# A change to a kernel

A Trainium2 kernel in Tile for eight cores. Each change is traced through the code before it is run; then its result is given, and at the end why.

## The inputs

From the reference program:

~~~python
D_MODEL = 1024
BATCH = 1
SEQ = 512
DEPTH = 1
DEC_BATCH = 1
DEC_SEQ = 1024
PAST_LEN = 128
GRID_W = 64
HEAD_DIM = 64
A_HEADS = 8
A_KV_HEADS = 2
A_GROUP = A_HEADS // A_KV_HEADS
B_HEADS = 8
NA_ROWS_MAX = 8
NA_COLS = 16
Q_BLOCK = 128
D_FF = 4 * D_MODEL
ROPE_THETA = 10000.0
ALPHA = (2 * DEPTH) ** 0.25
BETA = (8 * DEPTH) ** -0.25
EPS = 1e-6
A_Q = A_HEADS * HEAD_DIM
A_KV = A_KV_HEADS * HEAD_DIM
B_W = B_HEADS * HEAD_DIM
N_IN = A_Q + 2 * A_KV + 3 * B_W + 2 * D_MODEL
SPLIT_POINTS = [A_Q, A_Q + A_KV, A_Q + 2 * A_KV, A_Q + 2 * A_KV + B_W,
                A_Q + 2 * A_KV + 2 * B_W, A_Q + 2 * A_KV + 3 * B_W,
                A_Q + 2 * A_KV + 3 * B_W + D_MODEL]
RPB_R = 2 * NA_ROWS_MAX - 1
RPB_C = 2 * NA_COLS - 1
kernel_name = "hybrid_gqa_natten_deepnorm_encoder"
_drawn_inputs = setup_float32
def setup_float32(seed: int = 0) -> dict:
    key = jax.random.key(0)
    ks = jax.random.split(key, 20)
    f32 = jnp.float32
    nrm = lambda k, shape, s: jax.random.normal(k, shape, f32) * s
    return {
        "x_prompt": nrm(ks[0], (BATCH, SEQ, D_MODEL), 1.0),
        "x_sample": nrm(ks[1], (DEC_BATCH, DEC_SEQ, D_MODEL), 1.0),
        "c_prompt": nrm(ks[2], (BATCH, D_MODEL), 1.0),
        "c_sample": nrm(ks[3], (DEC_BATCH, D_MODEL), 1.0),
        "w_ada": nrm(ks[4], (DEPTH, D_MODEL, 6 * D_MODEL), 0.5 * D_MODEL ** -0.5),
        "b_ada": nrm(ks[5], (DEPTH, 6 * D_MODEL), 0.02),
        "w_in": nrm(ks[6], (DEPTH, D_MODEL, N_IN), D_MODEL ** -0.5),
        "q_norm_a": 1.0 + nrm(ks[7], (DEPTH, HEAD_DIM), 0.05),
        "k_norm_a": 1.0 + nrm(ks[8], (DEPTH, HEAD_DIM), 0.05),
        "rpb_b": nrm(ks[9], (DEPTH, B_HEADS, RPB_R, RPB_C), 0.1),
        "w_out_a": nrm(ks[10], (DEPTH, A_Q, D_MODEL), A_Q ** -0.5),
        "w_out_b": nrm(ks[11], (DEPTH, B_W, D_MODEL), B_W ** -0.5),
        "w_out": nrm(ks[12], (DEPTH, D_MODEL, D_MODEL), BETA * D_MODEL ** -0.5),
        "ln_mix_g": 1.0 + nrm(ks[13], (DEPTH, D_MODEL), 0.05),
        "ln_mix_b": nrm(ks[14], (DEPTH, D_MODEL), 0.02),
        "w_ff1": nrm(ks[15], (DEPTH, D_MODEL, D_FF), D_MODEL ** -0.5),
        "w_ff2": nrm(ks[16], (DEPTH, D_FF, D_MODEL), BETA * D_FF ** -0.5),
        "ln_ff_g": 1.0 + nrm(ks[17], (DEPTH, D_MODEL), 0.05),
        "ln_ff_b": nrm(ks[18], (DEPTH, D_MODEL), 0.02),
    }
def setup_float32(seed=0):
    import zlib
    import numpy as np
    out = dict(_drawn_inputs(seed))
    spreads = {}
    factors = {'q_norm_a': 8.0, 'k_norm_a': 8.0, 'rpb_b': 8.0, 'ln_mix_b': 2.807, 'ln_ff_b': 2.909}
    for name, (base, spread) in spreads.items():
        noise = np.random.default_rng([zlib.crc32(name.encode()), seed]).standard_normal(out[name].shape)
        drawn = base * np.exp(spread * noise) if base else spread * noise
        out[name] = __import__('jax').numpy.asarray(drawn.astype(out[name].dtype))
    for name, factor in factors.items():
        out[name] = (out[name] * factor).astype(out[name].dtype)
    return out
def setup_inputs():
    return {k: jnp.asarray(v).astype(jnp.bfloat16) for k, v in setup_float32(0).items()}
~~~

## The kernel

This version passes the check below.

~~~python
import numpy as np
import ml_dtypes
from concourse import mybir
import concourse.bass as bass
A = mybir.AluOpType
AF = mybir.ActivationFunctionType
AX = mybir.AxisListType.X
BF = mybir.dt.bfloat16
FH = mybir.dt.float16
F32 = mybir.dt.float32
W8 = ("core_a", "core_b", "hbm")
EPS = 1e-6
ALPHA = 2.0 ** 0.25
NEG = -1e30
def input_shard_spec():
    return {
        "x_sample": (None, W8, None),
        "x_prompt": (None, W8, None),
        "w_ada": (None, W8, None),
        "c_prompt": (None, W8),
        "c_sample": (None, W8),
        "rpb_b": (None, W8, None, None),
    }
def _consts():
    c = np.zeros((128, 832), np.float32)
    c[:, 0:128] = np.eye(128)
    for p in range(128):
        c[p, (128 if p < 64 else 704) + p % 64] = 1.0
        c[p, (192 if p < 64 else 768) + (p % 64 ^ 1)] = 1.0
        c[p, 256 + 64 * (p // 64):256 + 64 * (p // 64) + 64] = 1.0 / 64
    c[:, 384:512] = 1.0 / 1024
    for i in range(4):
        for dc in range(31):
            c[32 * i + dc, 512 + 78 + i - dc] = 1.0
    for q in range(64):
        cs = min(max(q - 8, 0), 48)
        m = np.full(64, NEG)
        m[cs:cs + 16] = 0.0
        c[q, 640:704] = m
        c[q + 64, 640:704] = m
    return c.astype(ml_dtypes.bfloat16)
def _rope():
    out = np.zeros((8, 128, 2, 192), np.float16)
    inv = 1.0 / (10000.0 ** (np.arange(16) * 2.0 / 32))
    for r in range(8):
        t = np.concatenate([np.arange(128) + 128 * r, np.arange(64) + 64 * r])
        ang = np.concatenate([(t // 64)[:, None] * inv[None], (t % 64)[:, None] * inv[None]], -1)
        for d in range(64):
            co, si = np.cos(ang[:, d // 2]), np.sin(ang[:, d // 2])
            for h in (0, 64):
                out[r, d + h, 0] = co
                out[r, d + h, 1] = si if d % 2 == 0 else -si
    return out
def kernel(tc, ins, outs):
    nc = tc.nc
    G = [list(range(8))]
    cst_d = nc.inline_tensor(_consts(), name="cst_d")
    rope_d = nc.inline_tensor(_rope(), name="rope_d")
    pid = nc.gpsimd.partition_id()
    V, S, P, T = nc.vector, nc.scalar, nc.gpsimd, nc.tensor
    with tc.sbuf_pool(name="sb", bufs=1) as sb, tc.psum_pool(name="pp", bufs=1) as pp, \
            tc.manual_schedule(engines={mybir.EngineType.SP}):
        def st(shape, dt, name, tag=None, bufs=1):
            return sb.tile(shape, dt, name=name, tag=tag or name, bufs=bufs)
        cnt = [0]
        PB = {"S": 3, "ST": 3, "O": 2}
        def ps(tag):
            cnt[0] += 1
            return pp.tile([128, 512], F32, name=f"ps{cnt[0]}", tag=tag, bufs=PB[tag])
        def mm(out, l, r, start=True, stop=True):
            return T.matmul(out, l, r, start=start, stop=stop, skip_group_check=True)
        rr = [0]
        def evac(out, in_, scale=None, eng=None):
            rr[0] += 1
            e = eng or ("act" if rr[0] % 2 else "dve")
            if e == "act":
                S.activation(out, in_, AF.Copy, scale=1.0 if scale is None else scale)
            elif scale is None:
                V.tensor_copy(out, in_)
            else:
                V.tensor_scalar(out=out, in0=in_, scalar1=float(scale), scalar2=None, op0=A.mult)
        eps = st([128, 1], F32, "eps")
        V.memset(eps[:], EPS)
        S.preload_act_table_set("natural_log_exp_and_others")
        wada1 = st([128, 4096], BF, "wada1", tag="w", bufs=12)
        wada2 = st([128, 4096], BF, "wada2", tag="w", bufs=12)
        cc_ = st([128, 2], BF, "cc_")
        xs = st([128, 1024], BF, "xs")
        xp = st([64, 1024], BF, "xp")
        cst = st([128, 832], BF, "cst")
        rope = st([128, 2, 192], FH, "rope")
        rows = st([50, 128], BF, "rows")
        rows2 = st([32, 128], BF, "rows2")
        rpb = st([16, 31], BF, "rpb")
        nc.sync.dma_start(out=cc_[:, 0:1], in_=ins["c_sample"][0].rearrange("(p o) -> p o", o=1))
        nc.scalar.dma_start(out=cc_[:, 1:2], in_=ins["c_prompt"][0].rearrange("(p o) -> p o", o=1))
        nc.sync.dma_start(out=xs[:], in_=ins["x_sample"][0])
        nc.scalar.dma_start(out=cst[:, 0:128], in_=cst_d[:, 0:128])
        nc.scalar.dma_start(out=wada1[:, 0:2048], in_=ins["w_ada"][0][:, 0:2048])
        nc.sync.dma_start(out=xp[:], in_=ins["x_prompt"][0])
        nc.sync.dma_start(out=rows[0:48], in_=ins["b_ada"][0].rearrange("(a b) -> a b", b=128))
        nc.scalar.dma_start(out=cst[:, 128:832], in_=cst_d[:, 128:832])
        nc.gpsimd.dma_start(out=rpb[0:15], in_=ins["rpb_b"][0, 0])
        nc.gpsimd.dma_start(out=rope[:], in_=rope_d[bass.ds(pid, 1)].rearrange("o p a b -> (o p) a b"))
        for i, nm in enumerate(["q_norm_a", "k_norm_a"]):
            nc.gpsimd.dma_start(out=rows[48 + i:49 + i].rearrange("p (j d) -> p j d", j=2),
                              in_=ins[nm][0:1].unsqueeze(1).to_broadcast([1, 2, 64]))
        ident = cst[:, 0:128]
        ones_d = cst[:, 384:512]
        NB = 12
        wch = {}
        pieces = []
        def wload(key, view, width=4096):
            t = sb.tile([128, 4096], BF, name=f"w_{key}", tag="w", bufs=NB)
            k = view.shape[1]
            n = view.shape[2]
            tv = t[:, 0:k * n].rearrange("p (k n) -> p k n", k=k)
            hk = k // 2
            for a, b in ((0, hk), (hk, k)):
                i = nc.sync.dma_start(out=tv[:, a:b], in_=view[:, a:b])
                if len(pieces) >= 2:
                    tc.add_manual_dep(i.ins, pieces[-2].ins.name,
                                      mybir.DependencyInfo(mybir.DependencyClass.Sync, mybir.DependencyReason.DATA),
                                      reason="")
                pieces.append(i)
            wch[key] = tv
        win_v = ins["w_in"][0].rearrange("(k p) n -> p k n", p=128)
        def load_win(j):
            wload(f"in{j}", win_v[:, :, 512 * j:min(4352, 512 * j + 512)])
        load_win(1)
        in1b = pieces[-1]
        load_win(0)
        load_win(2)
        load_win(3)
        load_win(4)
        load_win(5)
        nc.sync.dma_start(out=wada2[:], in_=ins["w_ada"][0][:, 2048:6144])
        XU = st([128, 2, 8, 192], BF, "XU")
        xT, uT = XU[:, 0], XU[:, 1]
        xa = st([128, 8, 192], BF, "xa")
        pcol = st([128, 50], F32, "pcol")
        gcol = st([128, 32], BF, "gcol")
        gcolf = st([128, 32], F32, "gcolf")
        BB = st([128, 960], BF, "BB")
        BU = st([128, 512], BF, "BU")
        raw = st([64, 15, 64], BF, "raw", tag="nb", bufs=2)
        rq = st([128, 2, 192], FH, "rq")
        rk = st([128, 2, 192], FH, "rk")
        bbv = BB[:].rearrange("p (r c) -> p r c", c=64)
        buv = BU[:].rearrange("p (r c) -> p r c", c=64)
        cf = st([128, 2], F32, "cf")
        ce = st([128, 2], F32, "ce")
        cs = st([128, 2], BF, "cs")
        ms1 = st([128, 32], F32, "ms1")
        md1 = st([128, 8, 32], F32, "md1")
        mod1 = st([128, 16, 2], F32, "mod1")
        rp4 = st([128, 64], BF, "rp4")
        P.memset(rp4[:], 0.0)
        def tr8(src, n, tag="S"):
            t = ps(tag)
            tb = t[:].bitcast(BF)
            for k in range(8):
                T.transpose(tb[:, n * k:n * k + n], src[0:n, 128 * k:128 * k + 128], ident[0:n, 0:n])
            return tb[:, 0:8 * n].rearrange("p (k n) -> p k n", k=8)
        wz = st([128, 512], BF, "wz", tag="npT", bufs=3)
        V.memset(wz[:], 0.0)
        def warm(n):
            t = ps("ST")
            for i in range(n):
                mm(t[:], wz[:, 0:128], wz[:])
        rawx = []
        def startup():
            S.activation(ce[:], cc_[:], AF.Exp, scale=-1.0)
            V.tensor_scalar(out=ce[:], in0=ce[:], scalar1=1.0, scalar2=None, op0=A.add)
            V.reciprocal(out=cf[:], in_=ce[:])
            V.tensor_tensor(out=cs[:], in0=cc_[:], in1=cf[:], op=A.mult)
            warm(10)
            m1 = ps("ST")
            for i in range(16):
                mm(m1[:, 2 * i:2 * i + 2], wada1[:, 128 * i:128 * i + 128], cs[:])
            bs = st([128, 2, 6], F32, "bs")
            mv = st([128, 2], F32, "mv")
            rs_ = st([128, 1], F32, "rs_")
            xhs = st([128, 1024], BF, "xhs")
            xhp = st([64, 1024], BF, "xhp")
            pst = st([64, 4], F32, "pst")
            for j in range(2):
                V.bn_stats(out=bs[:, j], in_=xs[:, 512 * j:512 * j + 512])
            V.bn_aggr(out=mv[:], in_=bs[:].rearrange("p a b -> p (a b)"))
            c1 = V.tensor_copy(ms1[:], m1[:, 0:32])
            tc.add_manual_dep(in1b.ins, c1.ins.name,
                              mybir.DependencyInfo(mybir.DependencyClass.Sync, mybir.DependencyReason.DATA), reason="")
            with tc.collective(replica_groups=G, shared_outs=[md1[:]], sems=1) as cc:
                inc = cc.remote_dma_broadcast_einops(md1[:], ms1[:], remote_sem=cc.sems[0], repeat="R p f -> S p R f")
                cc.wait_inc(cc.sems[0], inc, acquire=[md1[:]])
            S.activation(rs_[:], mv[:, 1:2], AF.Ln, bias=eps[:])
            S.activation(rs_[:], rs_[:], AF.Exp, scale=-0.5)
            S.activation(xhp[:], xp[:], AF.Identity, accum_out=pst[:, 0:1])
            V.tensor_scalar(out=xhs[:], in0=xs[:], scalar1=mv[:, 0:1], scalar2=rs_[:], op0=A.subtract, op1=A.mult)
            V.tensor_scalar(out=pst[:, 0:1], in0=pst[:, 0:1], scalar1=-1.0 / 1024, scalar2=None, op0=A.mult)
            S.activation(xhp[:], xp[:], AF.Square, bias=pst[:, 0:1], accum_out=pst[:, 1:2])
            S.activation(pst[:, 2:3], pst[:, 1:2], AF.Ln, scale=1.0 / 1024, bias=eps[0:64])
            S.activation(pst[:, 2:3], pst[:, 2:3], AF.Exp, scale=-0.5)
            warm(2)
            h = tr8(xhs, 128)
            V.tensor_copy(xT[:, :, 0:128], h)
            pc = ps("O")
            pcb = pc[:].bitcast(BF)
            T.transpose(pcb[:, 0:50], rows[0:50], ident[0:50, 0:50])
            V.tensor_copy(pcol[:], pcb[:, 0:50])
            V.tensor_scalar(out=pcol[:, 8:24], in0=pcol[:, 8:24], scalar1=1.0, scalar2=None, op0=A.add)
            V.tensor_scalar(out=pcol[:, 32:48], in0=pcol[:, 32:48], scalar1=1.0, scalar2=None, op0=A.add)
            V.tensor_scalar(out=xhp[:], in0=xp[:], scalar1=pst[:, 0:1], scalar2=pst[:, 2:3], op0=A.add, op1=A.mult)
            rx = tr8(xs, 128)
            h = tr8(xhp, 64)
            rxp = tr8(xp, 64)
            V.tensor_reduce(out=mod1[:], in_=md1[:].rearrange("p r (t c) -> p t c r", c=2), axis=AX, op=A.add)
            V.tensor_tensor(out=mod1[:], in0=mod1[:], in1=pcol[:, 0:16].unsqueeze(2).to_broadcast([128, 16, 2]), op=A.add)
            t = ps("O")
            T.transpose(t[:].bitcast(BF)[0:31, 0:15], rpb[0:15, 0:31], ident[0:15, 0:15])
            for k in range(8):
                V.tensor_scalar(out=uT[:, k, 0:128], in0=xT[:, k, 0:128], scalar1=mod1[:, 8 + k, 0:1],
                                scalar2=mod1[:, k, 0:1], op0=A.mult, op1=A.add)
                if k == 0:
                    V.tensor_copy(xT[:, :, 128:192], h)
                if k < 5:
                    S.activation(uT[:, k, 128:192], xT[:, k, 128:192], AF.Identity, scale=mod1[:, 8 + k, 1:2],
                                 bias=mod1[:, k, 1:2])
                else:
                    P.tensor_scalar(out=uT[:, k, 128:192], in0=xT[:, k, 128:192], scalar1=mod1[:, 8 + k, 1:2],
                                    scalar2=mod1[:, k, 1:2], op0=A.mult, op1=A.add)
            for i in range(4):
                V.tensor_copy(rp4[32 * i:32 * i + 31, 15 * i:15 * i + 15], t[:].bitcast(BF)[0:31, 0:15])
            rawx.extend((rx, rxp))
            V.tensor_scalar(out=rk[:], in0=rope[:], scalar1=pcol[:, 49:50], scalar2=None, op0=A.mult)
            V.tensor_scalar(out=rq[:], in0=rope[:], scalar1=pcol[:, 48:49], scalar2=0.125, op0=A.mult, op1=A.mult)
        def bias_mm():
            for hf in range(2):
                t = ps("O")
                for c in range(8):
                    c0 = 32 * hf + 4 * c
                    mm(t[0:64, 60 * c:60 * c + 60], cst[:, 512 + 63 - c0:512 + 127 - c0], rp4[:, 0:60])
                S.activation(raw[:, :, 32 * hf:32 * hf + 32], t[0:64, 0:480].rearrange("p (c r) -> p r c", r=15), AF.Copy)
        def bias_tables():
            mk = cst[0:64, 640:704].unsqueeze(1)
            V.tensor_tensor(out=bbv[0:64], in0=raw[:], in1=mk.to_broadcast([64, 15, 64]), op=A.add)
            V.tensor_copy(bbv[64:128, 1:15], bbv[0:64, 0:14])
            V.tensor_copy(buv[0:64], bbv[0:64, 3:11])
            V.tensor_copy(buv[64:128], bbv[0:64, 3:11])
        def gparams():
            pc = ps("O")
            pcb = pc[:].bitcast(BF)
            T.transpose(pcb[:, 0:32], rows2[0:32], ident[0:32, 0:32])
            S.activation(gcol[:], pcb[:, 0:32], AF.Copy)
            S.activation(gcolf[:], pcb[:, 0:32], AF.Copy)
        P.memset(BB[64:128, 0:64], 0.0)
        SQK = st([128, 2, 8, 192], FH, "SQK")
        sQA, sKA = SQK[0:64, 0], SQK[0:64, 1]
        sQB = st([128, 8, 192], BF, "sQB")
        sKB = st([128, 8, 192], BF, "sKB")
        sV = st([128, 8, 192], BF, "sV")
        qa_s = st([128, 1024], FH, "qa_s")
        qa_p = st([128, 512], FH, "qa_p")
        ka_s = st([128, 1024], FH, "ka_s")
        ka_p = st([128, 512], FH, "ka_p")
        for t_, v_ in ((qa_s, 0.0), (qa_p, 0.0), (ka_s, 256.0), (ka_p, 256.0)):
            V.memset(t_[64:128], v_)
        qb_s = st([128, 1024], BF, "qb_s")
        qb_p = st([128, 512], BF, "qb_p")
        kb_s = st([128, 1024], BF, "kb_s")
        kb_p = st([128, 512], BF, "kb_p")
        v_s = st([128, 1024], BF, "v_s", tag="xhp")
        v_p = st([128, 512], BF, "v_p")
        tg = st([128, 16, 192], BF, "tg")
        NM = st([128, 12, 65], FH, "NM")
        V.memset(NM[:], 0.0)
        mxs = st([128, 12, 2], F32, "mxs")
        oSA = st([128, 8, 64], BF, "oSA", tag="md1")
        oSB = st([128, 8, 64], BF, "oSB")
        oPA = st([64, 8, 64], BF, "oPA")
        oPB = st([64, 8, 64], BF, "oPB")
        rec = st([128, 12], F32, "rec")
        nbm = st([128, 12, 4], F32, "nbm")
        nbr = st([128, 12], F32, "nbr")
        VT = st([128, 19, 129], BF, "VT")
        P.memset(VT[:, :, 64:65], 1.0)
        oaP = st([64, 512], BF, "oaP")
        obP = st([64, 512], BF, "obP")
        pcy = [0]
        def proj(i, tag=None, t=None, k0=0, k1=8):
            if t is None:
                pcy[0] += 1
                t = ps(tag or ("ST", "ST", "ST", "S")[pcy[0] % 4])
            ch = wch[f"in{i // 4}"]
            c = (i % 4) * 128
            for k in range(k0, k1):
                mm(t[:, 0:192], ch[:, k, c:c + 128], uT[:, k], start=(k == 0), stop=(k == 7))
            return t
        rst = {}
        def ropeA(i):
            t = proj(i)
            sq = st([128, 192], BF, f"sq{i}", tag="sq", bufs=2)
            S.activation(sq[:], t[:, 0:192], AF.Square)
            rst[i] = [t, sq]
        def ropeB(i):
            t, sq = rst[i]
            r = ps("O")
            mm(r[:, 0:192], cst[:, 256:384], sq[:])
            rl = st([128, 192], F32, f"rl{i}", tag="rl", bufs=2)
            S.activation(rl[:], r[:, 0:192], AF.Ln, bias=eps[:])
            S.activation(rl[:], rl[:], AF.Exp, scale=-0.5)
            qn = st([128, 192], FH, f"qn{i}", tag="qn", bufs=2)
            V.tensor_tensor(out=qn[:], in0=t[:, 0:192], in1=rl[:], op=A.mult)
            ab = st([128, 2, 192], FH, f"ab{i}", tag="ab", bufs=2)
            tab = rk if i == 4 else rq
            V.tensor_tensor(out=ab[:], in0=qn[:].unsqueeze(1).to_broadcast([128, 2, 192]), in1=tab[:], op=A.mult)
            rst[i] = ab
        def ropeC(i):
            ab = rst[i]
            o = [ps("S"), ps("S")]
            for m_, st_ in ((0, True), (1, False)):
                for h in range(2):
                    c_ = (128, 704)[h] + 64 * m_
                    mm(o[h][0:64, 0:192], cst[:, c_:c_ + 64], ab[:, m_], start=st_, stop=not st_)
            for h in range(2):
                if i == 4:
                    evac(sKA[:, 4 * h], o[h][0:64, 0:192], eng="act")
                    V.tensor_copy(sKA[:, 4 * h + 1:4 * h + 4], sKA[:, 4 * h].unsqueeze(1).to_broadcast([64, 3, 192]))
                else:
                    evac(sQA[:, 2 * i + h], o[h][0:64, 0:192], eng=("act", "dve")[h])
        def bproj(j):
            dst, b, scale = (sQB, 6, 0.125) if j < 4 else (sKB, 10, None)
            t = proj(b + j % 4)
            e = ("act", "dve")[j % 2]
            evac(dst[64:128, 2 * (j % 4)], t[0:64, 0:192], scale, eng=e)
            evac(dst[64:128, 2 * (j % 4) + 1], t[64:128, 0:192], scale, eng=e)
        def vproj(j):
            if j == 0:
                t = proj(5)
                for g_ in range(2):
                    evac(sV[0:64, 4 * g_], t[64 * g_:64 * g_ + 64, 0:192], eng="act")
                    V.tensor_copy(sV[0:64, 4 * g_ + 1:4 * g_ + 4], sV[0:64, 4 * g_].unsqueeze(1).to_broadcast([64, 3, 192]))
            else:
                t = proj(13 + j)
                for g_ in range(2):
                    evac(sV[64:128, 2 * (j - 1) + g_], t[64 * g_:64 * g_ + 64, 0:192], eng=("act", "dve")[j % 2])
        def a2a(pairs):
            outs_ = [d for d, _ in pairs]
            with tc.collective(replica_groups=G, shared_outs=outs_, sems=len(pairs)) as cc:
                incs = []
                for i, (d, s_) in enumerate(pairs):
                    incs.append(cc.remote_dma_broadcast_einops(d, s_, remote_sem=cc.sems[i], rearrange="R p S f -> S p R f"))
                for i, (d, s_) in enumerate(pairs):
                    cc.wait_inc(cc.sems[i], incs[i], acquire=[d])
        def r8(ap):
            return ap.rearrange("p (r f) -> p r f", r=8)
        KD = {"p": (qa_p, ka_p, qb_p, kb_p, 4, 8), "s": (qa_s, ka_s, qb_s, kb_s, 8, 0)}
        def gS(kind, t, j):
            q, k, _, _, nkt, b = KD[kind]
            ix = b + t
            s_ = ps("S")
            mm(s_[:], q[:, 128 * t:128 * t + 128], k[:, 512 * j:512 * j + 512])
            V.tensor_reduce(out=mxs[:, ix, j:j + 1], in_=s_[:], axis=AX, op=A.max)
            if kind == "s" and j == 1:
                V.tensor_tensor(out=mxs[:, ix, 0:1], in0=mxs[:, ix, 0:1], in1=mxs[:, ix, 1:2], op=A.max)
            if kind == "p" or j == 1:
                V.tensor_scalar(out=NM[:, ix, 64:65], in0=mxs[:, ix, 0:1], scalar1=-1.0 / 256, scalar2=None, op0=A.mult)
        def gN(kind, h):
            q, b = KD[kind][0], KD[kind][5]
            t = ps("O")
            for j in range(4):
                mm(t[0:65, 128 * j:128 * j + 128], NM[:, b + 4 * h + j], ident)
            S.activation(q[64:65, 512 * h:512 * h + 512], t[64:65, :], AF.Copy)
        pts = {}
        def gT(kind, h, j):
            q, k = KD[kind][0:2]
            if j == 0:
                pts[kind, h] = st([128, 8, 512], BF, f"pt{kind}{h}", tag="pt", bufs=2)
            s_ = ps("ST")
            mm(s_[:], k[:, 128 * j:128 * j + 128], q[:, 512 * h:512 * h + 512])
            S.activation(pts[kind, h][:, j], s_[:], AF.Exp)
        def o_dst(sd, pd, kind, t):
            if kind == "s":
                return [(slice(0, 128), sd[:, t])]
            return [(slice(0, 64), pd[:, 2 * t]), (slice(64, 128), pd[:, 2 * t + 1])]
        gpo = {}
        def gPV(kind, h, t):
            nkt, b = KD[kind][4:6]
            pt = pts[kind, h]
            if t == 0:
                gpo[kind, h] = ps("O")
            o = gpo[kind, h]
            for j in range(nkt):
                mm(o[:, 65 * t:65 * t + 65], pt[:, j, 128 * t:128 * t + 128], VT[:, b + j, 0:65], start=(j == 0), stop=(j == nkt - 1))
            if t == 3:
                ix = b + 4 * h
                ov = o[:, 0:260].rearrange("p (t d) -> p t d", t=4)
                V.reciprocal(out=rec[:, ix:ix + 4], in_=ov[:, :, 64])
                if kind == "s":
                    V.tensor_tensor(out=oSA[:, 4 * h:4 * h + 4], in0=ov[:, :, 0:64],
                                    in1=rec[:, ix:ix + 4].unsqueeze(2).to_broadcast([128, 4, 64]), op=A.mult)
                else:
                    pv = oPA[:].rearrange("p (t o) d -> p o t d", o=2)
                    for o_ in range(2):
                        sl = slice(64 * o_, 64 * o_ + 64)
                        V.tensor_tensor(out=pv[:, o_], in0=ov[sl, :, 0:64],
                                        in1=rec[sl, ix:ix + 4].unsqueeze(2).to_broadcast([64, 4, 64]), op=A.mult)
        def vtrans(n0):
            if n0 < 12:
                src, o0 = (v_s, 0) if n0 < 8 else (v_p, 8)
                t = ps("O")
                tb = t[:].bitcast(BF)
                for j in range(4):
                    c = 128 * (n0 - o0 + j)
                    T.transpose(tb[:, 128 * j:128 * j + 128], src[:, c:c + 128], ident)
                sv = tb[:, 0:512].rearrange("p (j d) -> p j d", j=4)
                S.activation(VT[:, n0:n0 + 4, 0:64], sv[:, :, 0:64], AF.Copy)
                S.activation(VT[:, n0:n0 + 4, 65:129], sv[:, :, 64:128], AF.Copy)
            else:
                t = ps("O")
                tb = t[:].bitcast(BF)
                for j in range(7):
                    T.transpose(tb[:, 128 * j:128 * j + 128], v_s[:, 64 + 128 * j:192 + 128 * j], ident)
                S.activation(VT[:, 12:19, 65:129], tb[:, 0:896].rearrange("p (j d) -> p j d", j=7)[:, :, 64:128], AF.Copy)
        def nprep0():
            V.memset(qb_s[0:64], 0.0)
            V.memset(qb_p[0:64], 0.0)
            V.memset(kb_p[0:64], 0.0)
            V.memset(kb_s[0:64, 960:1024], 0.0)
        def nprep():
            lo = qb_s[0:64].rearrange("p (t h c) -> p t h c", t=8, h=2)[:, 2:6, 1]
            hi = qb_s[64:128].rearrange("p (t h c) -> p t h c", t=8, h=2)[:, 2:6, 1]
            V.tensor_copy(lo, hi)
            V.memset(hi, 0.0)
            V.tensor_copy(kb_s[0:64, 0:960], kb_s[64:128, 64:1024])
        nst = {}
        def win(kind, t):
            r = 2 * t
            rows_ = 16 if kind == "s" else 8
            return r, min(max(r - 4, 0), rows_ - 8), min(max(r - 3, 0), rows_ - 8)
        def nS(kind, t):
            q, k, b = KD[kind][2], KD[kind][3], KD[kind][5]
            ix = b + t
            r, w0, w1 = win(kind, t)
            s_ = ps("S")
            mm(s_[:], q[:, 128 * t:128 * t + 128], k[:, 64 * w0:64 * w0 + 512])
            if w0 == w1:
                off = (w0 - r + 7) * 64
                bias = BB[:, off:off + 512]
            else:
                bias = BU[:]
            sb_ = st([128, 512], F32, f"nb{ix}", tag="nb", bufs=2)
            V.tensor_tensor_reduce(out=sb_[:], in0=s_[:], in1=bias, scale=1.0, scalar=NEG, op0=A.add, op1=A.max,
                                   accum_out=nbm[:, ix, 0:1])
            V.tensor_scalar(out=nbm[:, ix, 1:2], in0=nbm[:, ix, 0:1], scalar1=-1.0, scalar2=None, op0=A.mult)
            nst[ix] = sb_
        def nE(kind, t):
            ix = KD[kind][5] + t
            p_ = st([128, 512], BF, f"np{ix}", tag="np", bufs=4)
            S.activation(p_[:], nst[ix][:], AF.Exp, bias=nbm[:, ix, 1:2], accum_out=nbm[:, ix, 2:3])
            nst[ix] = p_
        def nT(kind, t):
            ix = KD[kind][5] + t
            tp_ = ps("O")
            tb = tp_[:].bitcast(BF)
            for j in range(4):
                T.transpose(tb[:, 128 * j:128 * j + 128], nst[ix][:, 128 * j:128 * j + 128], ident)
            pT = st([128, 512], BF, f"npT{ix}", tag="npT", bufs=3)
            evac(pT[:], tb[:, 0:512], eng=("act", "dve")[t % 2])
            nst[ix] = pT
        def nPV(kind, t):
            ix = KD[kind][5] + t
            o = ps("O")
            diff = win(kind, t)[1] != win(kind, t)[2]
            for u in range(2):
                r, w0, w1 = win(kind, t + u)
                pT = nst[ix + u]
                v0 = 8 if kind == "p" else w0 // 2
                for j in range(4):
                    if diff:
                        mm(o[:, 128 * u:128 * u + 128], pT[:, 128 * j:128 * j + 128], VT[:, v0 + j:v0 + j + 13:12, 65:129],
                           start=(j == 0), stop=(j == 3))
                    else:
                        mm(o[:, 128 * u:128 * u + 64], pT[:, 128 * j:128 * j + 128], VT[:, v0 + j, 65:129],
                           start=(j == 0), stop=(j == 3))
            V.reciprocal(out=nbr[:, ix:ix + 2], in_=nbm[:, ix:ix + 2, 2])
            rb = nbr[:, ix:ix + 2].unsqueeze(2)
            ov = o[:, 0:256].rearrange("p (t w d) -> p t w d", t=2, w=2)
            if kind == "s" and not diff:
                V.tensor_tensor(out=oSB[:, t:t + 2], in0=ov[:, :, 0], in1=rb.to_broadcast([128, 2, 64]), op=A.mult)
            else:
                for o_ in range(2):
                    sl = slice(64 * o_, 64 * o_ + 64)
                    if kind == "s":
                        d = oSB[sl, t:t + 2]
                    else:
                        d = oPB[:, 2 * t:2 * t + 4].rearrange("p (t o) d -> p o t d", o=2)[:, o_]
                    V.tensor_tensor(out=d, in0=ov[sl, :, o_ if diff else 0], in1=rb[sl].to_broadcast([64, 2, 64]), op=A.mult)
        ms2 = st([128, 64], F32, "ms2")
        md2 = st([128, 8, 64], F32, "md2", tag="xhs")
        mod2 = st([128, 32, 2], F32, "mod2")
        def mod2_send():
            m2 = ps("O")
            for i in range(32):
                mm(m2[:, 2 * i:2 * i + 2], wada2[:, 128 * i:128 * i + 128], cs[:])
            V.tensor_copy(ms2[:], m2[:, 0:64])
            with tc.collective(replica_groups=G, shared_outs=[md2[:]], sems=1) as cc:
                inc = cc.remote_dma_broadcast_einops(md2[:], ms2[:], remote_sem=cc.sems[0], repeat="R p f -> S p R f")
                cc.wait_inc(cc.sems[0], inc, acquire=[md2[:]])
        def mod2_recv():
            V.tensor_reduce(out=mod2[:], in_=md2[:].rearrange("p r (t c) -> p t c r", c=2), axis=AX, op=A.add)
            V.tensor_tensor(out=mod2[:], in0=mod2[:], in1=pcol[:, 16:48].unsqueeze(2).to_broadcast([128, 32, 2]), op=A.add)
            V.tensor_scalar(out=mod2[:, 0:8], in0=mod2[:, 0:8], scalar1=0.5, scalar2=None, op0=A.mult)
        gps = {}
        def gate(i, hf):
            if hf == 0:
                gps[i] = proj(18 + i, "ST", None, 0, 4)
            else:
                t = proj(18 + i, None, gps[i], 4, 8)
                S.activation(tg[:, i], t[:, 0:192], AF.Tanh, scale=0.5)
        def kview(w, r0, r1, c0, c1):
            return ins[w][0][r0:r1, c0:c1].rearrange("(k p) n -> p k n", p=128)
        for j in range(6, 9):
            load_win(j)
        for i, nm in enumerate(["ln_mix_g", "ln_mix_b", "ln_ff_g", "ln_ff_b"]):
            nc.sync.dma_start(out=rows2[8 * i:8 + 8 * i], in_=ins[nm][0].rearrange("(a b) -> a b", b=128))
        wload("oa", kview("w_out_a", 0, 512, 0, 1024))
        wload("ob", kview("w_out_b", 0, 512, 0, 1024))
        wload("wo0", kview("w_out", 0, 1024, 0, 512))
        wload("wo1", kview("w_out", 0, 1024, 512, 1024))
        slots = [[] for _ in range(44)]
        def at(i, f, *a):
            slots[i].append((f, a))
        D = [("g", "p", t, 0) for t in range(4)]
        g8 = [("g", "s", t, j) for t in range(8) for j in range(2)]
        n12 = [("n", "p", t) for t in range(4)] + [("n", "s", t) for t in range(8)]
        for h in range(2):
            for i in range(4):
                D += [g8[8 * h + 2 * i], n12[4 * h + i], g8[8 * h + 2 * i + 1]]
        D += n12[8:]
        for i in range(4):
            at(6 + i, gT, "p", 0, i)
        for j in range(8):
            at(18 + j, gT, "s", 0, j)
            at(30 + j, gT, "s", 1, j)
        at(5, gN, "p", 0)
        at(17, gN, "s", 0)
        at(29, gN, "s", 1)
        for i, d in enumerate(D):
            if d[0] == "g":
                at(i, gS, *d[1:])
            else:
                at(i, nS, *d[1:])
                at(i + 1, nE, *d[1:])
                at(max(i + 3, 13 + d[2] // 2 if d[1] == "p" else 0), nT, *d[1:])
                if d[2] % 2:
                    at(max(i + 4, 14 + d[2] // 2 if d[1] == "p" else 0), nPV, d[1], d[2] - 1)
        for i, t in enumerate((8, 0, 4, 12)):
            at(11 + i // 2, vtrans, t)
        for t in range(4):
            at(15, gPV, "p", 0, t)
            at(28, gPV, "s", 0, t)
            at(40, gPV, "s", 1, t)
        at(20, a2a, [(r8(oaP[:]), oPA[:]), (r8(obP[:]), oPB[:])])
        at(22, mod2_send)
        at(3, nprep)
        at(34, mod2_recv)
        at(28, gparams)
        fill = [(vproj, (j,)) for j in range(5)] + [(a2a, ([(r8(v_s[:]), sV[:, :, 0:128]), (r8(v_p[:]), sV[:, :, 128:192])],))]
        fill += [(gate, (i, hf)) for i in (0, 1, 2, 3, 8, 9, 10, 11, 4, 5, 6, 7, 12, 13, 14, 15) for hf in range(2)]
        with tc.manual_schedule(engines={mybir.EngineType.PE, mybir.EngineType.Activation, mybir.EngineType.DVE}):
            startup()
            with nc.named_scope("qkv"):
                ropeA(4)
                bproj(0)
                bproj(1)
                ropeB(4)
                S.activation(xa[:, :, 0:128], rawx[0], AF.Copy, scale=ALPHA)
                S.activation(xa[:, :, 128:192], rawx[1], AF.Copy, scale=ALPHA)
                vproj(0)
                ropeA(0)
                ropeA(1)
                ropeC(4)
                ropeB(0)
                ropeA(2)
                ropeB(1)
                ropeC(0)
                ropeA(3)
                ropeB(2)
                ropeC(1)
                bproj(2)
                ropeB(3)
                ropeC(2)
                bproj(3)
                bproj(4)
                ropeC(3)
                a2a([(r8(ka_s[0:64]), sKA[:, :, 0:128]), (r8(qa_s[0:64]), sQA[:, :, 0:128]),
                     (r8(ka_p[0:64]), sKA[:, :, 128:192]), (r8(qa_p[0:64]), sQA[:, :, 128:192])])
                bias_mm()
                nprep0()
                for j in range(5, 8):
                    bproj(j)
                bias_tables()
                a2a([(r8(qb_s[64:128]), sQB[64:128, :, 0:128]), (r8(kb_s[64:128]), sKB[64:128, :, 0:128]),
                     (r8(qb_p[64:128]), sQB[64:128, :, 128:192]), (r8(kb_p[64:128]), sKB[64:128, :, 128:192])])
                vproj(1)
                vproj(2)
            cyc = [0]
            dtags = ["S", "ST"]
            def dps():
                cyc[0] += 1
                return ps(dtags[cyc[0] % len(dtags)])
            GR = {"p": (128, 64, 1), "s": (0, 128, 0), "s0": (0, 64, 0), "s1": (64, 64, 0)}
            def gsl(grp):
                c0, n, ci = GR[grp]
                return slice(c0, c0 + n), n, ci
            mix = st([128, 8, 192], BF, "mix", tag="sV")
            OTp = st([128, 2, 4, 64], BF, "OTp", tag="sKB")
            def attn_out(grp, oa, ob):
                sl, n, ci = gsl(grp)
                opp, opt, wop = {}, {}, {}
                def ot(i, k):
                    if grp == "p":
                        return OTp[:, i, k]
                    return H_[i][:, 3072 + 128 * k:3200 + 128 * k]
                def tr():
                    for i, o in ((0, oa), (1, ob)):
                        t = dps()
                        tb = t[:].bitcast(BF)
                        for j in range(4):
                            T.transpose(tb[:, n * j:n * j + n], o[0:n, 128 * j:128 * j + 128], ident[0:n, 0:n])
                        d = OTp[:, i].rearrange("p k n -> p (k n)") if grp == "p" else H_[i][:, 3072:3584]
                        evac(d, tb[:, 0:4 * n], eng=("act", "dve")[i])
                def op(g4, i, j0, j1):
                    w = ("oa", "ob")[i]
                    if j0 == 0:
                        opp[i] = dps()
                    for j in range(j0, j1):
                        for k in range(4):
                            mm(opp[i][:, n * j:n * j + n], wch[w][:, k, 128 * (4 * g4 + j):128 * (4 * g4 + j) + 128], ot(i, k),
                               start=(k == 0), stop=(k == 3))
                    if j1 < 4:
                        return
                    tt = st([128, 512], BF, f"t{i}{grp}{g4}", tag=("np", "npT")[i], bufs=(4, 3)[i])
                    opt[i] = tt[:, 0:4 * n].rearrange("p (j n) -> p j n", j=4)
                    V.scalar_tensor_tensor(out=opt[i], in0=tg[:, 8 * i + 4 * g4:8 * i + 4 * g4 + 4, sl], scalar=1.0,
                                           in1=opp[i][:, 0:4 * n].rearrange("p (j n) -> p j n", j=4), op0=A.add, op1=A.mult)
                    if i:
                        V.tensor_tensor(out=mix[:, 4 * g4:4 * g4 + 4, sl], in0=opt[0], in1=opt[1], op=A.add)
                def wo(f, h):
                    if h == 0:
                        wop[f] = dps()
                    t = wop[f]
                    for k in range(4 * h, 4 * h + 4):
                        mm(t[:, 0:n], wch[f"wo{f // 4}"][:, k, 128 * (f % 4):128 * (f % 4) + 128], mix[:, k, sl], start=(k == 0), stop=(k == 7))
                    if h == 0:
                        return
                    V.scalar_tensor_tensor(out=Y1[:, f, 0, sl], in0=t[:, 0:n], scalar=mod2[:, f, ci:ci + 1], in1=xa[:, f, sl], op0=A.mult, op1=A.add)
                    if f % 2:
                        S.activation(Y1[:, f - 1:f + 1, 1, sl], Y1[:, f - 1:f + 1, 0, sl], AF.Square)
                    if f >= 4:
                        stat(grp, Y1, f - 4)
                def ws():
                    for k in range(4, 8):
                        stat(grp, Y1, k)
                ops = [lambda g4=g4, i=i, h=h: op(g4, i, 2 * h, 2 * h + 2) for g4 in range(2) for i in range(2) for h in range(2)]
                order = [(0, 0), (1, 0), (2, 0), (3, 0)]
                for f in range(8):
                    order.append((f, 1))
                    if f < 4:
                        order.append((f + 4, 0))
                return [tr] + ops, [lambda f=f, h=h: wo(f, h) for f, h in order], ws
            fill = fill[3:]
            p_ops, p_wo, p_tail = attn_out("p", oaP, obP)
            fill += [(f, ()) for f in p_ops]
            fi = 0
            for i, sl in enumerate(slots):
                n = 3 if i == 1 else 99 if i == 43 else 0 if i in (2, 5) else 1
                for _ in range(n):
                    if fi < len(fill):
                        f, a_ = fill[fi]
                        fi += 1
                        with nc.named_scope("F_" + f.__name__):
                            f(*a_)
                for f, a_ in sl:
                    with nc.named_scope(f.__name__):
                        f(*a_)
            oaS = st([128, 512], BF, "oaS", tag="qb_p")
            obS = st([128, 512], BF, "obS", tag="kb_p")
            with nc.named_scope("a2aOs"):
                a2a([(r8(oaS[:]), oSA[:]), (r8(obS[:]), oSB[:])])
            S.preload_act_table_set("natural_log_exp_and_others")
            for j in range(8):
                wload(f"f1{j}", kview("w_ff1", 0, 1024, 512 * j, 512 * j + 512))
            for j in range(8):
                wload(f"f2{j}", kview("w_ff2", 512 * j, 512 * j + 512, 0, 1024))
            H_ = [st([128, 4096], BF, f"H{i}", tag="pt", bufs=2) for i in range(2)]
            Hf = H_
            Hk = [h_[:, 0:3072].rearrange("p (k n) -> p k n", k=16) for h_ in Hf]
            Y1 = st([128, 8, 2, 192], BF, "Y1", tag="XU")
            X1 = st([128, 8, 2, 192], BF, "X1", tag="SQK")
            xn = st([128, 8, 192], BF, "xn")
            x1a = st([128, 8, 192], BF, "x1a", tag="sQB")
            u2 = st([128, 8, 192], BF, "u2", tag="sKB")
            m2b = st([128, 16, 2], BF, "m2b")
            def H(i, sl):
                return Hk[i // 16][:, i % 16, sl]
            stp = {}
            def stat(grp, y, k):
                sl, n, ci = gsl(grp)
                if k == 0:
                    stp[grp] = ps("O")
                mm(stp[grp][:, 0:2 * n], ones_d, y[:, k, :, sl], start=(k == 0), stop=(k == 7))
            def bn_(col, n):
                return col.unsqueeze(2).to_broadcast([128, 8, n])
            def ln_steps(grp, y, out, gcols, bcols, gf, bf_):
                sl, n, ci = gsl(grp)
                cnt[0] += 1
                u = cnt[0]
                mu = st([128, 128], BF, f"mu{u}", tag="mu", bufs=2)
                mf = st([128, 128], F32, f"mf{u}", tag="mf", bufs=1)
                va = st([128, 128], F32, f"va{u}", tag="va", bufs=2)
                rb = st([128, 128], BF, f"rb{u}", tag="rb", bufs=2)
                def s1():
                    t, t2 = stp[grp][:, 0:n], stp[grp][:, n:2 * n]
                    S.activation(mf[:, 0:n], t[:, 0:n], AF.Square)
                    V.tensor_copy(mu[:, 0:n], t[:, 0:n])
                    V.tensor_tensor(out=va[:, 0:n], in0=t2[:, 0:n], in1=mf[:, 0:n], op=A.subtract)
                def hv(h):
                    return slice(4 * h, 4 * h + 4)
                def b4(ap):
                    return ap[:, 0:n].unsqueeze(1).to_broadcast([128, 4, n])
                def s2(h):
                    if h == 0:
                        S.activation(va[:, 0:n], va[:, 0:n], AF.Ln, bias=eps[:])
                        S.activation(rb[:, 0:n], va[:, 0:n], AF.Exp, scale=-0.5)
                    V.tensor_tensor(out=xn[:, hv(h), sl], in0=y[:, hv(h), 0, sl], in1=b4(mu), op=A.subtract)
                def s3(h):
                    V.tensor_tensor(out=xn[:, hv(h), sl], in0=xn[:, hv(h), sl], in1=b4(rb), op=A.mult)
                def s4(h):
                    k = 3 + h
                    P.tensor_scalar(out=out[:, k, sl], in0=xn[:, k, sl], scalar1=gf[:, k:k + 1], scalar2=bf_[:, k:k + 1], op0=A.mult, op1=A.add)
                    for k in ((0, 1), (2,))[h]:
                        S.activation(out[:, k, sl], xn[:, k, sl], AF.Identity, scale=gf[:, k:k + 1], bias=bf_[:, k:k + 1])
                    if h == 0:
                        V.tensor_tensor(out=xn[:, 5:8, sl], in0=xn[:, 5:8, sl], in1=gcols[:, 5:8].unsqueeze(2).to_broadcast([128, 3, n]), op=A.mult)
                    else:
                        V.tensor_tensor(out=out[:, 5:8, sl], in0=xn[:, 5:8, sl], in1=bcols[:, 5:8].unsqueeze(2).to_broadcast([128, 3, n]), op=A.add)
                return [s1] + [lambda f=f, h=h: f(h) for f in (s2, s3, s4) for h in range(2)]
            def mid_steps(grp):
                sl, n, ci = gsl(grp)
                a_ = ln_steps(grp, Y1, X1[:, :, 0], gcol[:, 0:8], gcol[:, 8:16], gcolf[:, 0:8], gcolf[:, 8:16])
                def q(h):
                    if h == 0:
                        S.activation(X1[:, 0:4, 1, sl], X1[:, 0:4, 0, sl], AF.Square)
                    else:
                        V.tensor_tensor(out=X1[:, 4:8, 1, sl], in0=X1[:, 4:8, 0, sl], in1=X1[:, 4:8, 0, sl], op=A.mult)
                def m():
                    for k in range(8):
                        stat(grp, X1, k)
                b_ = ln_steps(grp, X1, u2, m2b[:, 8:16, ci], m2b[:, 0:8, ci], mod2[:, 16:24, ci], mod2[:, 8:16, ci])
                def xa1():
                    P.tensor_scalar(out=x1a[:, :, sl], in0=X1[:, :, 0, sl], scalar1=ALPHA, scalar2=None, op0=A.mult)
                return a_ + [lambda: q(0), lambda: q(1)] + [m] + b_ + [xa1]
            def ff1(grp):
                sl, n, ci = gsl(grp)
                gw = 256 // n
                t_ = [None]
                def t1(i):
                    if i % gw == 0:
                        t_[0] = dps()
                    t = t_[0]
                    o = i % gw
                    for k in range(8):
                        mm(t[:, n * o:n * o + n], wch[f"f1{i // 4}"][:, k, 128 * (i % 4):128 * (i % 4) + 128], u2[:, k, sl], start=(k == 0), stop=(k == 7))
                    if o < gw - 1:
                        return
                    rl = st([128, 256], BF, f"rl{grp}{i}", tag="rlu", bufs=3)
                    S.activation(rl[:, 0:gw * n], t[:, 0:gw * n], AF.Relu)
                    rv = rl[:, 0:gw * n].rearrange("p (g n) -> p g n", g=gw)
                    V.tensor_tensor(out=Hk[i // 16][:, i % 16 - gw + 1:i % 16 + 1, sl], in0=rv, in1=rv, op=A.mult)
                return [lambda i=i: t1(i) for i in range(32)]
            zz = st([128, 128], BF, "zz", tag="v_p")
            V.memset(zz[:], 0.0)
            hold = [None]
            def ff2a(f):
                if f == 0:
                    hold[0] = ps("O")
                    mm(hold[0][:], zz[:], wch["f20"][:, 0, 0:512], start=True, stop=False)
                for k in range(16):
                    mm(hold[0][:, 64 * f:64 * f + 64], wch[f"f2{k // 4}"][:, k % 4, 128 * f:128 * f + 128], H(k, gsl("p")[0]),
                       start=False, stop=False)
            def ff2(grp, row0, o_):
                sl, n, ci = gsl(grp)
                gi = ("p", "s0", "s1").index(grp)
                tt = [None]
                st8 = st([64, 8, 6], F32, f"st8{grp}", tag="st8", bufs=1)
                mv = st([64, 4], F32, f"fmv{grp}", tag="fmv", bufs=2)
                def tr(f):
                    if f == 0:
                        tt[0] = ps("ST")[:].bitcast(BF)
                    T.transpose(tt[0][:, 128 * f:128 * f + 128], Y2[:, gi, f], ident)
                    V.bn_stats(out=st8[:, f], in_=tt[0][0:64, 128 * f:128 * f + 128])
                def t1(f):
                    if grp == "p":
                        t, k0 = hold[0][:, 64 * f:64 * f + 64], 16
                    else:
                        t, k0 = dps(), 0
                    for k in range(k0, 32):
                        mm(t[:, 0:n], wch[f"f2{k // 4}"][:, k % 4, 128 * f:128 * f + 128], H(k, sl), start=(k == k0 and k0 == 0), stop=(k == 31))
                    V.scalar_tensor_tensor(out=Y2[:, gi, f, 0:64], in0=t[:, 0:n], scalar=mod2[:, 24 + f, ci:ci + 1], in1=x1a[:, f, sl], op0=A.mult, op1=A.add)
                    if f:
                        tr(f - 1)
                yc = st([64, 1024], BF, f"yc{grp}", tag="qa_s")
                ysb = st([64, 1024], BF, f"ysb{grp}", tag="nb", bufs=2)
                C = [slice(0, 512), slice(512, 1024)]
                def f0():
                    tr(7)
                    V.bn_aggr(out=mv[:, 0:2], in_=st8[:].rearrange("p a b -> p (a b)"))
                    S.activation(mv[:, 2:3], mv[:, 1:2], AF.Ln, bias=eps[0:64])
                    S.activation(mv[:, 2:3], mv[:, 2:3], AF.Exp, scale=-0.5)
                    f1(0)
                    V.scalar_tensor_tensor(out=mv[:, 3:4], in0=mv[:, 0:1], scalar=-1.0, in1=mv[:, 2:3], op0=A.mult, op1=A.mult)
                tq = st([64, 512], F32, f"tq{grp}", tag="ka_s")
                def f1(h):
                    if h == 0:
                        V.scalar_tensor_tensor(out=tq[:], in0=tt[0][0:64, C[0]], scalar=mv[:, 0:1], in1=gR[:, C[0]], op0=A.subtract, op1=A.mult)
                    else:
                        S.activation(yc[:, C[1]], tt[0][0:64, C[1]], AF.Identity, scale=mv[:, 2:3], bias=mv[:, 3:4])
                def f2(h):
                    if h == 0:
                        V.scalar_tensor_tensor(out=ysb[:, C[0]], in0=tq[:], scalar=mv[:, 2:3], in1=bR[:, C[0]], op0=A.mult, op1=A.add)
                    else:
                        V.tensor_tensor(out=yc[:, C[1]], in0=yc[:, C[1]], in1=gR[:, C[1]], op=A.mult)
                        V.tensor_tensor(out=ysb[:, C[1]], in0=yc[:, C[1]], in1=bR[:, C[1]], op=A.add)
                def f3():
                    ev = [sb.tile([64, 8, 512], BF, name=f"ev{grp}{hf}", tag="w", bufs=NB) for hf in range(2)]
                    with tc.collective(replica_groups=G, shared_outs=[ev[0][:], ev[1][:]], sems=2) as cc:
                        inc = [cc.remote_dma_broadcast_einops(ev[hf][:], ysb[:, 512 * hf:512 * hf + 512], remote_sem=cc.sems[hf],
                                                              repeat="R p f -> S p R f") for hf in range(2)]
                        for hf in range(2):
                            cc.wait_inc(cc.sems[hf], inc[hf], acquire=[ev[hf][:]])
                    tok = o_.shape[1] // 8
                    ov = o_[0].rearrange("(r p) d -> p r d", p=tok)
                    for hf in range(2):
                        nc.sync.dma_start(out=ov[row0:row0 + 64, :, 512 * hf:512 * hf + 512], in_=ev[hf][:])
                return [lambda f=f: t1(f) for f in range(8)], [[f0], [lambda: f1(1), lambda: f2(0)], [lambda: f2(1), f3]]
            def run(name, main, side=()):
                side = list(side)
                for i, f in enumerate(main):
                    with nc.named_scope(name):
                        f()
                    for f2 in (side[i] if i < len(side) else ()):
                        with nc.named_scope(name + "_side"):
                            f2()
            V.tensor_copy(m2b[:], mod2[:, 8:24])
            run("attn_out_p", p_wo)
            s_ops, s_wo, s_tail = attn_out("s", oaS, obS)
            m_ = mid_steps("p")
            run("attn_out_s", s_ops + s_wo, [[p_tail], [m_[0]], [m_[1]], [m_[2]], [m_[3]], [m_[4]], [m_[5]], [], [m_[6]],
                                             [m_[7]], [m_[8]], [], [], [], [m_[9]], [], [m_[10]], [m_[11]], [m_[12]], [m_[13]], [m_[14]], [m_[15]], [m_[16]], [m_[17]]])
            m_ = mid_steps("s")
            m_ = [s_tail] + m_[:9] + [None] * 12 + m_[9:]
            run("ff1_p", ff1("p") + [lambda f=f: ff2a(f) for f in range(8)], [[f] if f else [] for f in m_])
            run("ff1_s", ff1("s"))
            dtags[:] = ["S"]
            Y2 = st([128, 3, 8, 128], BF, "Y2", tag="XU")
            V.memset(Y2[:, :, :, 64:128], 0.0)
            gR = st([64, 1024], BF, "gR", tag="qb_s")
            bR = st([64, 1024], BF, "bR", tag="kb_s")
            nc.sync.dma_start(out=gR[:], in_=ins["ln_ff_g"][0:1].to_broadcast([64, 1024]))
            nc.sync.dma_start(out=bR[:], in_=ins["ln_ff_b"][0:1].to_broadcast([64, 1024]))
            prev = []
            for grp, row0, o_ in (("p", 0, outs[0]), ("s0", 0, outs[1]), ("s1", 64, outs[1])):
                main, fin = ff2(grp, row0, o_)
                run("ff2_" + grp, main, prev)
                prev = fin
            run("fin", [f for l_ in prev for f in l_])
~~~

## The check

Each version is built for the chip and then run in the instruction-level simulator with its race detector on. The run must end, and the outputs must be finite and agree with the reference within bounds. A version can fail by a data race, a semaphore race, a deadlock, NaN or inf, wrong values, a read of memory that it has not written, or a refusal by the build. The simulator fills memory that was never written with NaN and refuses most reads of bytes that still belong to an earlier tile. Tile gives a tile its slot at its first write; tiles of one tag take their slots in the order in which the code first writes them, while other ready work may be reordered; a deadlock over slots is found when the kernel is built.

## Change 1, to the kernel above

~~~diff
--- before.py
+++ after.py
@@ -783,6 +783,8 @@
             zz = st([128, 128], BF, "zz", tag="v_p")
             V.memset(zz[:], 0.0)
             hold = [None]
+            g2p = st([128, 8], F32, "g2p")
+            V.tensor_copy(g2p[:], mod2[:, 24:32, 1])
             def ff2a(f):
                 if f == 0:
                     hold[0] = ps("O")
@@ -794,7 +796,7 @@
                 sl, n, ci = gsl(grp)
                 gi = ("p", "s0", "s1").index(grp)
                 tt = [None]
-                st8 = st([64, 8, 6], F32, f"st8{grp}", tag="st8", bufs=1)
+                st8 = st([64, 8, 6], F32, f"st8{grp}", tag="st8", bufs=2)
                 mv = st([64, 4], F32, f"fmv{grp}", tag="fmv", bufs=2)
                 def tr(f):
                     if f == 0:
@@ -808,6 +810,8 @@
                         t, k0 = dps(), 0
                     for k in range(k0, 32):
                         mm(t[:, 0:n], wch[f"f2{k // 4}"][:, k % 4, 128 * f:128 * f + 128], H(k, sl), start=(k == k0 and k0 == 0), stop=(k == 31))
+                    if grp == "p":
+                        return
                     V.scalar_tensor_tensor(out=Y2[:, gi, f, 0:64], in0=t[:, 0:n], scalar=mod2[:, 24 + f, ci:ci + 1], in1=x1a[:, f, sl], op0=A.mult, op1=A.add)
                     if f:
                         tr(f - 1)
@@ -844,7 +848,14 @@
                     ov = o_[0].rearrange("(r p) d -> p r d", p=tok)
                     for hf in range(2):
                         nc.sync.dma_start(out=ov[row0:row0 + 64, :, 512 * hf:512 * hf + 512], in_=ev[hf][:])
-                return [lambda f=f: t1(f) for f in range(8)], [[f0], [lambda: f1(1), lambda: f2(0)], [lambda: f2(1), f3]]
+                def pe():
+                    hv_ = hold[0][:].rearrange("p (f n) -> p f n", f=8)
+                    V.tensor_tensor(out=Y2[:, gi, :, 0:64], in0=hv_, in1=g2p[:].unsqueeze(2).to_broadcast([128, 8, 64]), op=A.mult)
+                    V.tensor_tensor(out=Y2[:, gi, :, 0:64], in0=Y2[:, gi, :, 0:64], in1=x1a[:, :, sl], op=A.add)
+                def ptr():
+                    for f in range(7):
+                        tr(f)
+                return [lambda f=f: t1(f) for f in range(8)], ([[pe], [ptr]] if grp == "p" else []) + [[f0], [lambda: f1(1), lambda: f2(0)], [lambda: f2(1), f3]]
             def run(name, main, side=()):
                 side = list(side)
                 for i, f in enumerate(main):
~~~

### Trace

1. The diff, hunk by hunk.
   - Hunk 1: new tile `g2p` [128,8] F32, own tag, filled by `V.tensor_copy(g2p[:], mod2[:, 24:32, 1])`.
   - Hunk 2: tag `st8` goes from one slot to two (192 bytes each).
   - Hunk 3: for `"p"`, `t1` returns after its matmuls, so no per-`f` evacuation of `hold` and no `tr(f - 1)`.
   - Hunk 4: `pe` evacuates the whole `hold` bank to `Y2[:, 0, :, 0:64]` and adds `x1a`; `ptr` runs `tr(0)` to `tr(6)`. Both are put in front of the `"p"` side list, which grows from 3 to 5 entries.

2. Who writes `g2p` before it is read? `mod2` is written in `mod2_recv` at slot 34; its last write touches only `mod2[:, 0:8]`. The copy stands after the slot loop on the same manually ordered DVE, and Tile adds the same-engine wait. Columns 24 to 31 with index 1 equal `mod2[:, 24 + f, ci:ci + 1]` for `GR["p"]`, where ci = 1. The values match the removed scalar.

3. Space. Growth is 192 + 32 = 224 bytes, but the pool is nearly full, so bytes per partition are added, each tile padded to 32.
   - `w` 12 × 8192 = 98304; `eps`, `cc_` 64; `xs`, `xp` 4096; `cst` 1664; `rope` 768; `rows`, `rows2`, `rpb` 576: 105472.
   - `XU` 6144, `xa` 3072, `pcol` 224, `gcol`, `gcolf` 192, `BB`, `BU` 2944, `nb` 4096, `rq`, `rk` 1536, `cf`, `ce`, `cs` 96: 123776.
   - `ms1` 128, `md1` 1024, `mod1`, `rp4` 256, `npT` 3072, `bs`, `mv`, `rs_` 128, `xhs`, `xhp` 4096, `pst` 32: 132512.
   - `SQK` 6144, `sQB`, `sKB`, `sV` 9216, the eight q/k tiles 12288, `v_p` 1024, `tg` 6144, `NM` 1568, `mxs` 96: 168992.
   - `oSB`, `oPA`, `oPB` 3072, `rec`, `nbm`, `nbr` 320, `VT` 4928, `oaP`, `obP` 2048, `sq`, `rl`, `qn`, `ab` 4608: 183968.
   - `pt` 16384, `np` 4096, `ms2`, `mod2` 512, `xn` 3072, `m2b` 64, `mu`, `mf`, `va`, `rb` 2560, `rlu` 1536, `st8` 192, `fmv` 64: 212448.
   With the change, 212672. The Trainium skill's SBUF page gives 224 KiB less 16 KiB scratch, about 208 KiB = 212992 bytes. It fits by 320 bytes on this count; a small hidden reservation would have to exceed that.

4. Does `hold` survive until `pe`? It is a `ps("O")` tile, first written in `ff2a(0)`. Its bank is started once, by the `zz` matmul with `start=True` over all 512 columns; every later matmul has start False, since `k0` is 16 for `"p"`. The skill's PSUM page says such matmuls add where the bit is set, so all eight column groups hold full sums after `t1(7)`. From then on `dps()` yields only tag `S`, and `tr` uses `ST`; no further `O` tile is requested. Tile's read-after-write wait puts `pe` behind the last matmul, and it reads a bank that PE no longer writes.

5. Is each new operand legal and aligned? `hv_` is [128,8,64] F32 from PSUM; group f occupies columns 64f to 64f+63, exactly where `ff2a` and `t1` wrote it. `g2p` broadcast is [128,8,64] in SBUF, so there is one PSUM tensor input. The second op takes `Y2[:, 0, :, 0:64]` and `x1a[:, :, 128:192]`, both [128,8,64] starting at partition 0, so the quadrant hang of the VectorE page does not arise. In-place output equals in0 element for element. The bf16 product is rounded once more before the add, about 2^-9 relative of one addend: small beside bf16 outputs elsewhere.

6. Are all steps executed? `run("ff2_s0", main, prev)` has 8 main steps; side entry i follows main i: `t1(0)` then `pe`, `t1(1)` then `ptr`, `t1(2)` then `f0`, `t1(3)` then `f1(1)`, `f2(0)`, `t1(4)` then `f2(1)`, `f3`. Five entries fit within eight, so nothing is dropped. `f0` supplies `tr(7)` before `bn_aggr`, completing all eight `st8` groups.

7. Does the changed order of first writes deadlock `st8`? In the s0 run, `t1(1)` calls s0 `tr(0)`, which writes `st8s0` first; then `ptr` writes `st8p`. s0's tile lives until its `f0`, in the s1 run after `t1(0)`. One slot would block `st8p` on s0 statistics that stand later on the same DVE queue; two slots hold both. `st8s1` is first written in s1's `t1(1)`, after s0's `bn_aggr` freed its slot. The cycle does not form.

8. `ST` banks: s0's `tt` comes first, then p's, then s1's, with 3 slots. Earlier `ST` tiles from `ff1` are drained by the Relu on ACT ahead of these steps. p's `tt` holds 8 × 128 bf16 = 2048 bytes, one bank, and is last read by `f1(1)` in side entry 3. Even with s0's and s1's alive, there is no shortage.

9. Does `tr` read written bytes of `Y2`? Columns 64:128 come from `V.memset(Y2[:, :, :, 64:128], 0.0)`, columns 0:64 of gi 0 from `pe`, which precedes `ptr` on DVE, with PE waiting on it. `x1a` for p was written by `xa1` in the `attn_out_s` run, and nothing else takes tag `sQB` afterwards.

10. Tail tiles: `fmv`, `yc`, `tq`, `ysb`, and `ev` keep the order p, s0, s1, since p's `f3` lands at s0's `t1(4)` and s0's `f0` in the s1 run. `ev` for p takes two of 12 `w` slots beside eight `f2` weights; s0's pair makes 12. s1's pair comes in `fin`, after the last weight read. All close.

11. Weighing: the order change at `st8` is the riskiest new access, closed by `tag="st8", bufs=2`; the whole-bank read in `pe` is ordered by the dependency on `hold`. The remaining doubt is the 320-byte SBUF margin and the extra rounding. The forecast is that the version passes.

Verdict before the run: it passes the check (chance of passing: 84 in 100).

### Result

The version passed the check.

## Why change 1 passed

A near version deadlocked:

~~~text
concourse.bass_interp.DeadlockException: Deadlock detected!
Tile st8p_3025 (needed by I-3250, InstBNStats from kernel.py::805) is waiting for a slot of tag 'st8' of pool 'sb' (bufs=1); all of that tag's slots are held by st8s0_3166.
If the tiles on a line above must be live at the same time, raise bufs= for their tag or give some of them another tag.
Core 0, ins I-3251, InstMatmult from kernel.py::804 deadlocked waiting for instruction I-3250, InstBNStats from kernel.py::805 to complete in instruction I-3251
Core 0, ins I-3252, InstBNStats from kernel.py::805 deadlocked waiting for instruction I-3251, InstMatmult from kernel.py::804 to complete in instruction I-3252
[cut]
~~~

From that version to this one:

~~~diff
--- before.py
+++ after.py
@@ -797,5 +797,5 @@
                 gi = ("p", "s0", "s1").index(grp)
                 tt = [None]
-                st8 = st([64, 8, 6], F32, f"st8{grp}", tag="st8", bufs=1)
+                st8 = st([64, 8, 6], F32, f"st8{grp}", tag="st8", bufs=2)
                 mv = st([64, 4], F32, f"fmv{grp}", tag="fmv", bufs=2)
                 def tr(f):
~~~

The change moves group p's transposes behind s0's first one. In `run("ff2_s0", main, prev)`, s0's `t1(1)` calls `tr(0)`, whose `V.bn_stats(out=st8[:, f], ...)` first writes `st8s0`. Only after that main step does the side entry call `ptr`, which first writes `st8p`. `st8s0` stays live until s0's own `bn_aggr` in `f0`, and that runs as a side entry of the s1 run, after its `t1(0)`. PE, Activation and DVE stand under `manual_schedule`, so their order as written cannot be changed to free the slot.

With `bufs=1` the slot would be freed only by instructions that stand behind the one waiting for it. The near version shows this: `st8p_3025`, needed by the `InstBNStats` I-3250, waits while the only slot is held by `st8s0_3166`, and the matmul I-3251 and the next `InstBNStats` I-3252 wait behind it. That version differs only in `bufs=1` against `bufs=2`.

With two slots both tiles are live together. `st8p` ends at p's `f0`, after s0's `t1(2)`; `st8s1` is first written in s1's `t1(1)`, when no more than one slot is held. The deciding rule, slot at first write in code order, comes from the checker's stated terms; the message confirms it.

On a chip. No chip run of this version is shown, and a pass in the simulator leaves that open.

The trace in hindsight. The forecast was right. Step 7 decided it: it found that `st8s0` is written before `st8p`, that s0's `f0` lies in the s1 run, and that one slot would block, which is the cycle the near version's message reports. Recounted, the SBUF sum is 212448 + 224 = 212672 bytes, as step 3 has it, against about 208 KiB.



The pass settles both open doubts of step 11 for the check: the pool fits, and the extra bf16 rounding of the product before the add stays within bounds. No step rested on left-out lines.

To carry over. When a group's first write to a shared tag is moved behind the next group's, list which tiles of that tag are live together under the fixed engine order, and check that `bufs` holds them all until each one's last reader.
